# A change to a kernel

A Trainium2 kernel in raw Bass. Each change is traced through the code before it is run; then its result is given, and at the end why.

## The inputs

From the reference program:

~~~python
D_MODEL = 1024
BATCH = 1
SEQ = 256
DEPTH = 2
N_HEADS_A = 8
HEAD_DIM_A = 64
KV_LATENT = 256
IDX_HEADS = 8
IDX_DIM = 64
TOPK_MAX = 256
Q_BLOCK = 128
SSM_D_INNER = 1024
SSM_HEADS = 16
SSM_HEAD_DIM = SSM_D_INNER // SSM_HEADS
SSM_GROUPS = 2
SSM_STATE = 128
SSM_CONV = 4
SSM_CHUNK = 128
SC_WIDTH = D_MODEL
SC_CONV = 3
D_FF = -(-8 * D_MODEL // (3 * 256)) * 256
EPS = 1e-6
A_SIZES = (N_HEADS_A * HEAD_DIM_A, KV_LATENT, IDX_HEADS * IDX_DIM, IDX_DIM, IDX_HEADS)
B_SIZES = (SSM_D_INNER, SSM_D_INNER + 2 * SSM_GROUPS * SSM_STATE, SSM_HEADS)
D_IN_EVEN = sum(A_SIZES) + sum(B_SIZES)
D_OUT_EVEN = N_HEADS_A * HEAD_DIM_A + SSM_D_INNER
DEPTH_2 = 1
HEAD_DIM = 64
FOX_HEADS = 8
SWA_HEADS = 8
SWA_KV_HEADS = 2
SWA_GROUP = SWA_HEADS // SWA_KV_HEADS
WINDOW = 128
ROPE_THETA = 10000.0
N_GROUPS = 8
EXPERTS_PER_GROUP = 8
N_EXPERTS = N_GROUPS * EXPERTS_PER_GROUP
TOP_K = 2
D_EXPERT = D_MODEL // 2
MOE_BLOCK = 128
FOX_W = FOX_HEADS * HEAD_DIM
N_IN = sum(IN_SPLITS)
def setup_inputs(seed=0):
    out = dict(first_inputs(seed))
    for name, value in second_inputs(seed + 1).items():
        if name != "x":
            out[name + "_2"] = value
    return out
def setup_inputs(seed=0):
    import zlib
    import numpy as np
    out = dict(_drawn_inputs(seed))
    spreads = {}
    factors = {'l0_kv_norm': 5.283,
     'l1_ffn_norm': 3.944,
     'b_gate_2': 8.0,
     'attn_sinks_2': 5.156,
     'b_group_2': 8.0,
     'b_expert_2': 7.894,
     'l0_conv_b': 2.671,
     'l0_ssm_norm': 3.369}
    for name, (base, spread) in spreads.items():
        noise = np.random.default_rng([zlib.crc32(name.encode()), seed]).standard_normal(out[name].shape)
        drawn = base * np.exp(spread * noise) if base else spread * noise
        out[name] = __import__('jax').numpy.asarray(drawn.astype(out[name].dtype))
    for name, factor in factors.items():
        out[name] = (out[name] * factor).astype(out[name].dtype)
    return out
~~~

## The kernel

This version passes the check below. Parts that the changes do not touch are left out, as marked.

~~~python
from contextlib import ExitStack
import numpy as np
import concourse.bass as bass
from concourse import mybir
F32 = mybir.dt.float32
F32R = mybir.dt.float32r
I32 = mybir.dt.int32
ALU = mybir.AluOpType
ACT = mybir.ActivationFunctionType
AX_X = mybir.AxisListType.X
P = 128
T = 256
NT = T // P
D = 1024
KD = D // P
EPS = 1e-6
# ... lines 17 to 29 left out
N_GROUPS = 8
PER_GROUP = 8
N_EXPERTS = 64
D_EXPERT = 512
NE = D_EXPERT // P
CAP = 64
SLOTS = 6
SLOT = 4096
# ... lines 38 to 66 left out
        self.sem = {"act": act_drained, "dve": dve_drained}
# ... lines 68 to 88 left out
        for name, before in pairs:
# ... lines 90 to 112 left out
        drainer, _, k = self.info[name]
        return self.sem[drainer], k
    def bank_free(self, name):
        before = self.place[name][1]
        if before is None or before not in self.info:
# ... lines 118 to 124 left out
        self.last = [None] * SLOTS
        self.unit = {}
    def add(self, name, n_dma, release, slot=None):
        if slot is None:
            slot, self.next = self.next % SLOTS, self.next + 1
        before = self.last[slot]
        self.dmas[slot] += n_dma
        self.unit[name] = (slot, before, 16 * self.dmas[slot])
        self.last[slot] = release
# ... lines 134 to 137 left out
        slot, _, value = self.unit[name]
# ... lines 139 to 145 left out
    def add(self, name, words, release, at=None):
# ... lines 147 to 158 left out
        last = {}
# ... lines 160 to 165 left out
        self.eng, self.sem, self.base = eng, sem, 0
# ... lines 167 to 170 left out
def program(nc, d, out):
    with ExitStack() as ctx:
        def sb(name, shape, dt=F32):
            return ctx.enter_context(nc.sbuf_tensor(name, shape, dt))
        def sem(name):
            return ctx.enter_context(nc.semaphore(name))
# ... lines 177 to 180 left out
        norm_row = sb("norm_row", [P, D])
        stat = sb("stat", [P, STAT])
        w_router = sb("w_router", [P, KD, 72])
        with ExitStack() as float32_names:
            ring, xn, xnT, arena = [float32_names.enter_context(nc.sbuf_tensor(name, shape, F32)) for name, shape in (
# ... lines 186 to 199 left out
        def carve(*shape, of=arena):
            v = part(of, arena_at[0], shape)
            arena_at[0] += int(np.prod(shape))
            return v
# ... lines 204 to 207 left out
        def c(name, a=None, b=None):
            at, width = AT[name]
            a, b = (0, width) if a is None else (a, a + 1 if b is None else b)
            return small[:, at + a:at + b]
# ... lines 212 to 216 left out
        ss, mean, rstd = few(8, NT), few(8, NT), few(8, NT)
# ... lines 218 to 245 left out
        sp = few(7, NT * 16)
# ... lines 247 to 250 left out
        xn_lo_f = carve(KD, T, of=arena_r)
        XN_LO = {0: xn_r, 1: xn_r, 2: xn_lo_f, 3: xn_r, 4: xn_r}
        both_halves = stream_r[:, :].rearrange("p (i k t) -> p i k t", i=2, k=KD)
        sg_f, h_f, h_hi, h_lo = carve(2, T), carve(2, T), carve(2, T, of=arena_r), carve(2, T, of=arena_r)
        ffn_root, gate_n = arena[:, 0:T], part(arena, T, (2, T))
        ffn_squares = [arena[:, at:at + D] for at in (3 * T, 16 * T)]
        arena_at[0] = KD * T
        c_sb, cv, sc_conv = carve(2, T), carve(2, T + 2), carve(2, T)
        sc_hi, sc_lo = carve(KD, T, of=arena_r), carve(KD, T, of=arena_r)
        l1_root, l1_root2 = carve(T), carve(T)
        HIGH = [ARENA - FFN_WORDS * (i + 1) for i in range(FFN_RING)]
        arena_at[0] = shared - 4 * T
        sqT, skT, sv, fox_d = carve(4, T), carve(2, T), carve(NT, P), carve(2, 512)
        HIGH_OUT2 = [STREAM, 1024]
        mix_lo_2 = part(arena_r, arena_at[0], (KD, T))
        rope_x, rope_a, rope_b = carve(NT, 640), carve(640), carve(640)
        merged_hi, merged_lo = (part(arena_r, arena_at[0] + i * KD * T, (KD, T)) for i in range(2))
        squares_at = arena_at[0]
        gates = carve(2, KD, T)
        first_squares, second_squares = (part(arena, squares_at + i * NT * D, (NT, D)) for i in range(2))
        root4 = carve(T)
# ... lines 272 to 278 left out
        arena_at[0] = 0
        y_lo = carve(D, of=arena_r)
# ... lines 281 to 287 stand in the diff
        fold_g = part(w_router[:, :, :].rearrange("p a b -> p (a b)"), 0, (PER_GROUP, CAP))
        xg = part(xnT[:, :, :].rearrange("p k t -> p (k t)"), 0, (KD, CAP))
        y_hi = part(stream_r, KD * T + KD * P, (D,))
# ... lines 291 to 301 left out
        last_ss, last_m = few(NT, 2), few(NT)
        psum = ctx.enter_context(nc.psum_tensor("psum", [P, 8, 512], F32))
        small_in, row_in, router_in = sem("small_in"), sem("row_in"), sem("router_in")
# ... lines 305 to 313 left out
        squares, rstd_ready, xn_ready = sem("squares"), sem("rstd_ready"), sem("xn_ready")
# ... lines 315 to 341 left out
        m_gate_mm, m_sel_turned, m_selT, m_gate = sem("m_gate_mm"), sem("m_sel_turned"), sem("m_selT"), sem("m_gate")
        m_unit, m_silu, m_h = sem("m_unit"), sem("m_silu"), sem("m_h")
# ... lines 344 to 350 stand in the diff
        RES = [(tc, h) for tc in range(NT) for h in range(2)]
        def plan_norm(n):
# ... lines 353 to 388 left out
        def plan_out(name):
            for tc, h in RES:
# ... lines 391 to 479 left out
        for n, last, width, at in (("misc", "ik", N_MISC, HIGH_IN), ("iq", "iq1", 512, None), ("q", "q1", 512, None),
                                   ("xb0", "xb1", 512, HIGH_IN), ("kv", "v1", 0, None), ("xb1", "xb3", 512, None),
                                   ("xb2", "xb5", 512, HIGH_IN), ("z0", "z10", 512, None),
                                   ("z1", "z11", 512, None)):
# ... lines 484 to 490 left out
        def plan_rows(name, places):
            for i, at in enumerate(places):
                release = O.ready(f"{name}_11") if i == len(places) - 1 else part_release()
                W.add(f"{name}w{i}", 1, release)
                S.add(f"{name}w{i}", SLOT, release, at)
# ... lines 496 to 512 left out
        for i, (n, last, width) in enumerate((("fq", "fq1", 512), ("fk", "fk1", 512), ("fv", "fv1", 512),
# ... lines 514 to 517 left out
        for n in ("pf", "ps"):
            W.add(n, 1, O.ready(f"{n}3"))
            S.add(n, SLOT, O.ready(f"{n}3"))
        plan_rows("out2", HIGH_OUT2)
        MOE = [("w1", 0), ("w3", 0)]
        for e in range(1, PER_GROUP):
            MOE += [("w1", e), ("w3", e), ("w2", e - 1)]
# ... lines 525 to 535 stand in the diff
            -1 - (FIRST + i) % SLOTS for i in (4, 5)] + [X_ARENA[3]]
        assert len(X_PLACE) == X_SLOTS
        FFN1_DONE, FOX_BRANCH, SWA_BRANCH, FIRST_ROWS, LAST_ROWS = (
# ... lines 539 to 545 stand in the diff
        def x_dmas(i):
            return len(range(i, PASS, X_SLOTS))
        def x_sem(u):
            at = X_PLACE[u % X_SLOTS]
            if at < 0:
                return landed[-1 - at], 16 * W.dmas[-1 - at]
            return x_landed[X_ARENA.index(at)], 0
        LAST_BANK = (2, 3, 7, 0)
        BY_HALF = [(tc, h) for h in range(2) for tc in range(NT)]
        def bank(name):
            return psum[:, O.bank(name), :]
# ... lines 557 to 567 left out
        MISC_PART = [slice(i * 2 * N_MISC, (i + 1) * 2 * N_MISC) for i in range(4)]
        IQ_HALF = [slice(i * KD * 256, (i + 1) * KD * 256) for i in range(2)]
        NORMS = {0: 0, 1: 1, 2: 2, 3: 3, "first": 4, 4: 5, 5: 6, "last": 7}
# ... lines 571 to 575 left out
        H1_BANK, H3_BANK, Y_BANK, T_BANK, SMALL_BANK, XG_BANK, S_BANK = 0, 1, (4, 5), 6, 7, 3, (2, 3, 7, 4)
        def hi_lo_passes(x_hi, x_lo, u_hi, u_lo):
            return ((x_hi, u_hi), (x_hi, u_lo), (x_lo, u_hi))
        PREFETCH = MOE[:SLOTS]
        @block.sync
        def _(sp):
# ... lines 582 to 604 left out
            for i, at in enumerate(MISC_PART):
# ... lines 606 to 626 left out
            sp.dma_start(norm_row[:, :], d["final_norm"].to_broadcast([P, D])).then_inc(row_in, 16)
# ... lines 628 to 632 left out
            columns("sq", d["w_in2"][3])
            for i in range(2):
                columns(f"gf{i}", d["w_in2"][4 + i])
# ... lines 636 to 645 stand in the diff
            load("ps", (ring[:, W.slot("ps"), :], d["proj"][1]))
            rows("out2", d["out_w2"], 2)
            sp.wait_ge(x_final, NT)
            sp.dma_start(norm_row[:, :], d["moe_norm"].to_broadcast([P, D])).then_inc(row_in, 16)
            for u in range(1, X_SLOTS):
                sp.wait_ge(*X_FREE[u])
                expert_load(u, expert_of(u))
            sp.wait_ge(x_rows, NT)
            sp.dma_start(norm_row[:, :], d["final_norm2"].to_broadcast([P, D])).then_inc(row_in, 16)
            sp.wait_ge(r_pass, 1)
            passes = sp.value_load(passes_i[0:1, 0:1], min_val=1, max_val=T // CAP)
            with sp.Fori(0, passes) as p:
# ... lines 658 to 681 stand in the diff
            seen = [0]
            def begin(name):
                if O.bank_free(name):
# ... lines 685 to 697 left out
            def norm_T(n):
                for j in range(4):
                    begin(f"norm{n}_{j}")
                for tc in range(NT):
                    pe.wait_ge(xn_ready, tc + 1)
                    turn_rows(n, xn, tc)
            def residual_T(n, name):
                for j in range(4):
                    begin(f"norm{n}_{j}")
                for tc, h in RES:
# ... lines 708 to 719 left out
            def project(dst, n_norm, u, columns_of, width=P):
                for k in range(KD):
                    for i, (a, w) in enumerate(hi_lo_passes(xnT_r, XN_LO[n_norm], *u)):
# ... lines 723 to 744 left out
            def spread_root(n):
# ... lines 746 to 748 left out
                else:
                    pe.wait_ge(rstd_ready, NT * (NORMS[n] + 1))
# ... lines 751 to 1266 left out
            for tc, h in RES:
                begin(f"out2_{tc}{h}")
            for kc in range(4):
                last = out2_part(RES, (kc,))
            last.then_inc(part_used, 1)
            out2_part(RES[:3], (4, 5, 6, 7))
            out2_part(RES[3:], (4, 5))
            for tc, h in RES[:3]:
                turn_added(tc, h)
            out2_part(RES[3:], (6, 7))
# ... lines 1277 to 1289 left out
            mm(bank("rank")[:, 8:16], ones, g_hot[:, 0, :], start=True, stop=False)
            mm(bank("rank")[:, 8:16], strict, g_hot[:, 1, :], start=False, stop=True)
# ... lines 1292 to 1298 stand in the diff
                dst, w = H1_BANK if kind == "w1" else H3_BANK, x_slot(u)
                for k in range(KD):
                    side = k % 2 * CAP
                    last = mm(psum[side:side + CAP, dst, :], xg[:, k, :], w[:, k * D_EXPERT:(k + 1) * D_EXPERT],
                              start=(k < 2), stop=(k >= KD - 2), skip_group_check=True)
                last.then_inc(m_unit, 1)
            def fold(e, n):
                pe.wait_ge(m_raw, raws + (n * (2 * PER_GROUP) + (2 * e + 2)))
                if e == 0:
                    pe.wait_ge(m_gate, groups + (n + 1))
                else:
                    pe.wait_ge(m_h, experts + (n * PER_GROUP + e))
                for i in range(2):
                    turn = c("fold") if i == 0 else fold_g[:, e, :]
                    for j in range(NE):
                        last = mm(psum[:, T_BANK, (i * NE + j) * CAP:(i * NE + j + 1) * CAP],
# ... lines 1315 to 1332 stand in the diff
                last.then_inc(m_unit, 1)
            def gather(ready):
                pe.wait_ge(m_sel, ready)
                for k in range(KD):
                    for tc in range(NT):
                        last = mm(psum[:, XG_BANK, k * CAP:(k + 1) * CAP], xn[:, tc, k * P:(k + 1) * P], sel_g[:, tc, 0:CAP],
                                  start=(tc == 0), stop=(tc == NT - 1))
                last.then_inc(m_xg, 1)
            def gates_of():
                for tc in range(NT):
                    last = mm(psum[:, SMALL_BANK, 0:PER_GROUP], sel_g[:, tc, :], gate8[:, tc, :],
                              start=(tc == 0), stop=(tc == NT - 1))
                last.then_inc(m_gate_mm, 1)
            def turn_selection(n):
                pe.wait_ge(m_gate, groups + (n + 1))
                pe.wait_ge(m_scd, sent + (n * 4 + 2))
                for tc in range(NT):
                    last = nc.tensor.transpose(psum[:, SMALL_BANK, tc * P:(tc + 1) * P], sel_g[:, tc, :], ident)
                last.then_inc(m_sel_turned, 1)
            def send_back(n):
                for i, (tc, h) in enumerate(RES):
                    pe.wait_ge(m_y_lo, halves_out + (2 * n + h))
                    for part_y in (y_hi, y_lo):
                        last = mm(psum[:, S_BANK[i], :], sel_gT[:, tc * P:(tc + 1) * P],
                                  part_y[:, h * 512:(h + 1) * 512],
                                  start=(part_y is y_hi), stop=(part_y is y_lo))
                    last.then_inc(m_sc, 1)
            def residual_in_bank(i):
                tc, h = RES[i]
                mm(psum[:, LAST_BANK[i], :], ident, x[:, tc, h * 512:(h + 1) * 512], start=True, stop=False,
                   skip_group_check=True)
            def send_last(n):
                for h in range(2):
                    for part_y, ready in ((y_hi, (m_y_hi, halves_out + (2 * n + (h + 1)))),
                                          (y_lo, (m_y_lo, halves_out + (2 * n + (h + 2))))):
                        pe.wait_ge(*ready)
                        for tc in range(NT):
                            last = mm(psum[:, LAST_BANK[2 * tc + h], :], sel_gT[:, tc * P:(tc + 1) * P],
                                      part_y[:, h * 512:(h + 1) * 512], start=False, stop=(part_y is y_lo),
                                      skip_group_check=True)
                            if part_y is y_lo:
                                last.then_inc(m_sc, 1)
# ... lines 1375 to 1378 left out
            passes = pe.value_load(passes_i[0:1, 0:1], min_val=1, max_val=T // CAP)
            occupy(1)
            with pe.Fori(0, passes) as p:
                groups, experts = pe.snap(p * N_GROUPS), pe.snap(p * N_EXPERTS)
                raws, sent, halves_out = pe.snap(p * (2 * N_EXPERTS)), pe.snap(p * (4 * N_GROUPS)), pe.snap(p * (2 * N_GROUPS))
                landings = {k: pe.snap(p * (16 * k)) for k in sorted({x_dmas(i) for i in range(X_SLOTS)})}
                def unit_landed(u):
                    semaphore, before = x_sem(u)
                    return semaphore, landings[x_dmas(u % X_SLOTS)] + (before + 16 * (u // X_SLOTS + 1))
# ... lines 1388 to 1394 stand in the diff
                        else:
                            expert_in(u, n)
# ... lines 1397 to 1404 stand in the diff
                            turn_selection(n)
                        if at == GATHER_AT and not final:
                            pe.wait_ge(m_selT, groups + (n + 1))
                            gather(groups + (n + 2))
                            gates_of()
# ... lines 1410 to 1416 stand in the diff
                with pe.If(p + 1 < passes):
                    pe.wait_ge(m_scd, sent + (4 * N_GROUPS + 2))
                    gather(groups + (N_GROUPS + 1))
        @block.scalar
        def _(act):
            A = nc.scalar.activation
            def square(n, source, dump=(xn[:, 0, :], xn[:, 1, :])):
                for tc in range(NT):
                    act.wait_ge(*source(tc))
                    A(dump[tc], x[:, tc, :], ACT.Square, accum_out=ss[:, NORMS[n], tc:tc + 1]).then_inc(squares, 1)
            def added(name):
                return lambda tc: O.drained(f"{name}_{tc}1")
            def norm_T(n):
                for j in (0, 2):
                    act.wait_ge(*O.ready(f"norm{n}_{j}"))
                    for kk in range(2):
                        k = 2 * j + kk
                        last = A(xnT[:, k, :], bank(f"norm{n}_{j}")[:, kk * T:(kk + 1) * T], ACT.Copy, scale=c(GAIN[n], k))
                    last.then_inc(act_drained, 1)
            def norm_T_hi(n):
                for j in range(4):
                    act.wait_ge(*O.ready(f"norm{n}_{j}"))
                    for kk in range(2):
                        k = 2 * j + kk
                        last = A(xnT_r[:, k, :], bank(f"norm{n}_{j}")[:, kk * T:(kk + 1) * T], ACT.Copy, scale=gain(n, k))
                    last.then_inc(x_high, 1)
            def split(name):
# ... lines 1444 to 1447 left out
                A(hi, ring[:, W.slot(name), 0:hi.shape[-1]], ACT.Copy).then_inc(w_high, 1)
            def copy(name, dst, width=512, func=ACT.Copy):
# ... lines 1450 to 1479 left out
            def ffn(n, before, after):
# ... lines 1481 to 1485 left out
                with act.Fori(0, NF // FFN_RING) as i:
                    for b in range(FFN_RING):
                        nxt, slot = b + 2, FFN_SLOT[n][(b + 2) % FFN_RING]
                        act.wait_ge(landed[slot], i * 16 + W.landed(f"ffn{n}_{nxt}")[1])
                        A(arena_r[:, FFN_HIGH[n][nxt % FFN_RING]:][:, 0:FFN_WORDS], ring[:, slot, 0:FFN_WORDS],
                          ACT.Copy).then_inc(w_high, 1)
# ... lines 1492 to 1498 left out
            for i, at in enumerate(MISC_PART):
                act.wait_ge(*((misc_in[i], 16) if i < 3 else W.landed("misc")))
                A(high_half("misc")[:, at], ring[:, W.slot("misc"), at],
                  ACT.Copy).then_inc(misc_high if i < 3 else w_high, 1)
            norm_T_hi(0)
            for i, at in enumerate(IQ_HALF):
                act.wait_ge(*((iq_in, 16) if i == 0 else W.landed("iq")))
                A(high_half("iq")[:, at], ring[:, W.slot("iq"), at], ACT.Copy).then_inc(iq_high if i == 0 else w_high, 1)
# ... lines 1507 to 1509 left out
            for tc in range(NT):
                act.wait_ge(*O.drained(f"misc{tc}"))
                A(work[:, tc, :], ckv[:, tc, :], ACT.Square, accum_out=ss_kv[:, tc, :]).then_inc(kv_sq, 1)
# ... lines 1513 to 1527 left out
            A(sp[:, 1, :], sp[:, 0, :], ACT.Exp, scale=-1.0).then_inc(sp_exp, 1)
# ... lines 1529 to 1536 left out
            for j in range(6):
# ... lines 1538 to 1540 left out
                A(xp[:, j % 2, :, 3:259], bank2(f"xb{j}"), ACT.Copy).then_inc(act_drained, 1)
# ... lines 1542 to 1579 left out
            def group_hi(g):
                for j in (2 * g, 2 * g + 1):
                    act.wait_ge(*O.ready(f"yT{j}"))
                    for kk in range(2):
                        k = 2 * j + kk
                        last = A(mix_hi[:, 4 + k, :], bank(f"yT{j}")[:, kk * T:(kk + 1) * T], ACT.Copy,
                                 scale=c("ssm_norm", k))
# ... lines 1587 to 1636 left out
            A(f_u, f_tmp[:, 0, :], ACT.Exp, scale=-1.0).then_inc(f_exp, 1)
# ... lines 1638 to 1665 left out
            def square_row(n, tc):
                act.wait_ge(*O.drained(f"out2_{tc}1"))
                A(xn[:, tc, :], x[:, tc, :], ACT.Square, accum_out=ss[:, NORMS[n], tc:tc + 1]).then_inc(squares, 1)
            square_row(5, 0)
            for tc, h in RES[:3]:
                name = f"norm5_{tc}{h}"
                act.wait_ge(*O.ready(name))
                A(xnT[:, 4 * h:4 * h + 4, tc * P:(tc + 1) * P], bank(name).rearrange("p (k t) -> p k t", k=4),
                  ACT.Copy).then_inc(act_drained, 1)
# ... lines 1675 to 1680 left out
            passes = act.value_load(passes_i[0:1, 0:1], min_val=1, max_val=T // CAP)
            def gathered(ready):
                act.wait_ge(m_xg, ready)
                A(xg[:, :, :], psum[:, XG_BANK, :].rearrange("p (k c) -> p k c", k=KD), ACT.Copy).then_inc(m_xg_ready, 1)
            def selection(ready):
# ... lines 1686 to 1692 stand in the diff
            def hidden_silu(e, n):
                act.wait_ge(m_fold, experts + (n * PER_GROUP + (e + 1)))
                A(act_e.rearrange("p a b -> p (a b)"), psum[:, T_BANK, 0:NE * CAP], ACT.Silu).then_inc(m_silu, 1)
            def result_hi(i):
                A(y_hi[:, i * 512:(i + 1) * 512], psum[:, Y_BANK[i], :], ACT.Copy).then_inc(m_y_hi, 1)
# ... lines 1698 to 1708 stand in the diff
                            gathered(groups + (n + 2))
                    act.wait_ge(m_y_half, groups + (n + 1))
                    result_hi(0)
                    act.wait_ge(m_unit, units + (n + 1) * NM)
                    result_hi(1)
# ... lines 1714 to 1726 stand in the diff
            step = Steps(dve, dve_step)
            def drain(name, ins):
                ins.then_inc(dve_drained, 1)
# ... lines 1730 to 1743 left out
            def split_rows(name, i):
                if i == 0:
                    dve.wait_ge(*S.high(name))
                hi, slot, at = high_half(name).bitcast(F32), W.slot(name), slice(i * D, (i + 1) * D)
# ... lines 1748 to 1750 left out
            def norm_rows(n):
                for tc in range(NT):
                    dve.wait_ge(x_in[tc], 16)
                    dve.wait_ge(rstd_ready, tc + 1)
                    V.tensor_scalar(xn[:, tc, :], x[:, tc, :], rstd[:, NORMS[n], tc:tc + 1], None,
# ... lines 1756 to 1769 left out
            def scaled_norm(n, done, row):
                dve.wait_ge(row_in, row)
                for tc in range(NT):
                    dve.wait_ge(rstd_ready, NT * NORMS[n] + tc + 1)
# ... lines 1774 to 1862 left out
            def ffn(n, after):
# ... lines 1864 to 1866 left out
                def hidden(i, b, rows_read=None):
                    j, b = i * FFN_RING + (n * NF + b + 1), b % 2
                    gate, up = gu[b]
                    dve.wait_ge(ffn_in, j)
                    V.tensor_reduce(gate_n[:, b, :], gate.rearrange("p i t -> p t i"), AX_X, ALU.add).then_inc(gate_summed, 1)
                    dve.wait_ge(gate_summed, j)
                    V.tensor_tensor(gate_n[:, b, :], gate_n[:, b, :], ffn_root, ALU.mult).then_inc(ffn_scaled, 1)
                    V.tensor_reduce(h_f[:, b, :], up.rearrange("p i t -> p t i"), AX_X, ALU.add).then_inc(up_summed, 1)
                    dve.wait_ge(up_summed, j)
                    V.tensor_tensor(h_f[:, b, :], h_f[:, b, :], ffn_root, ALU.mult).then_inc(up_scaled, 1)
                    dve.wait_ge(up_scaled, j)
                    dve.wait_ge(ffn_silu, j)
                    V.tensor_tensor(h_f[:, b, :], sg_f[:, b, :], h_f[:, b, :], ALU.mult).then_inc(h_made, 1)
                    dve.wait_ge(h_made, j)
                    if rows_read:
                        dve.wait_ge(ffn_part, rows_read)
                    V.tensor_copy(h_hi[:, b, :], h_f[:, b, :]).then_inc(h_rounded, 1)
                    dve.wait_ge(h_rounded, j)
                    V.tensor_tensor(h_lo[:, b, :], h_f[:, b, :], h_hi[:, b, :].bitcast(F32), ALU.subtract).then_inc(ffn_h, 1)
# ... lines 1886 to 2093 left out
            dve.wait_ge(rstd_ready, NT * (NORMS[4] + 1))
            V.tensor_tensor(root12, rstd[:, NORMS["first"], :], rstd[:, NORMS[4], :], ALU.mult).then_inc(root12_ready, 1)
# ... lines 2096 to 2113 left out
            V.tensor_scalar(cosr[:, :, :], cosr[:, :, :], -1.0, float(np.pi / 2), ALU.mult, ALU.add).then_inc(angles, 1)
# ... lines 2115 to 2177 left out
            def row(tc):
                dve.wait_ge(rstd_ready, NT * NORMS[5] + tc + 1)
                V.scalar_tensor_tensor(xn[:, tc, :], x[:, tc, :], rstd[:, NORMS[5], tc:tc + 1], norm_row[:, :],
                                       ALU.mult, ALU.mult).then_inc(x_rows, 1)
            def logits(tc):
                name = f"router{tc}"
                dve.wait_ge(rstd_ready, NT * NORMS[5] + tc + 1)
                dve.wait_ge(*O.ready(name))
                drain(name, V.scalar_tensor_tensor(r_log[:, tc, :], bank(name)[:, 0:72], rstd[:, NORMS[5], tc:tc + 1],
# ... lines 2187 to 2189 left out
            dve.wait_ge(row_in, 32)
# ... lines 2191 to 2211 left out
            V.engine_nop().then_inc(m_sc, 4)
# ... lines 2213 to 2225 left out
            def select(group):
                for tc in range(NT):
                    last = V.tensor_scalar(sel_g[:, tc, :].rearrange("p (a b) -> p a b", a=2),
                                           c("iota").unsqueeze(1).to_broadcast([P, 2, CAP]), rank[:, tc:tc + 1],
# ... lines 2230 to 2232 left out
            step(V.tensor_scalar(passes_f, most, float(CAP), 1.0, ALU.is_gt, ALU.add))
            for full in range(2, T // CAP):
                step(V.scalar_tensor_tensor(passes_f, most, float(full * CAP), passes_f, ALU.is_gt, ALU.add))
# ... lines 2236 to 2240 left out
            def gates_in_fold(ready):
                dve.wait_ge(m_gate_mm, ready)
                V.tensor_tensor(fold_g[:, :, :], c("fold").unsqueeze(1).to_broadcast([P, PER_GROUP, CAP]),
                                psum[:, SMALL_BANK, 0:PER_GROUP].unsqueeze(2).to_broadcast([P, PER_GROUP, CAP]),
                                ALU.mult).then_inc(m_gate, 1)
            dve.wait_ge(m_xg, 1)
            V.tensor_copy(xg[:, :, :], psum[:, XG_BANK, :].rearrange("p (k c) -> p k c", k=KD)).then_inc(m_xg_ready, 1)
# ... lines 2248 to 2254 left out
            step(V.tensor_tensor(e_w2, e_w1, e_x, ALU.mult))
            step(V.tensor_tensor(e_hot1[:, :, :], e_hot1[:, :, :], per_token(e_w1, 8), ALU.mult))
            step(V.tensor_tensor(e_hot2[:, :, :], e_hot2[:, :, :], per_token(e_w2, 8), ALU.mult))
# ... lines 2258 to 2263 stand in the diff
                    part_x = x[:, tc, h * 512:(h + 1) * 512]
# ... lines 2265 to 2271 stand in the diff
                dve.wait_ge(m_y_hi, halves_out + (n * 2 + (i + 1)))
                V.tensor_tensor(y_lo[:, at], psum[:, Y_BANK[i], :], y_hi[:, at].bitcast(F32), ALU.subtract).then_inc(m_y_lo, 1)
            with dve.Fori(0, passes) as p:
                groups, experts = dve.snap(p * N_GROUPS), dve.snap(p * N_EXPERTS)
                sent, halves_out = dve.snap(p * (4 * N_GROUPS)), dve.snap(p * (2 * N_GROUPS))
                with dve.If(p > 0):
                    dve.wait_ge(m_sc, sent + 4)
                    for i, (tc, h) in enumerate(RES):
                        V.tensor_copy(x[:, tc, h * 512:(h + 1) * 512], psum[:, LAST_BANK[i], :]).then_inc(m_scd, 1)
                    dve.wait_ge(m_sel_turned, groups)
                    select(0)
# ... lines 2283 to 2292 stand in the diff
                            dve.wait_ge(m_sel_turned, groups + (n + 1))
                            if final:
                                V.tensor_scalar(rank, rank, float(CAP), None, ALU.subtract).then_inc(scaled_ready, 1)
                                dve.wait_ge(scaled_ready, p + (1 + NT))
                            else:
                                select(n + 1)
                        if at == GATHER_AT and not final:
                            gates_in_fold(groups + (n + 2))
# ... lines 2301 to 2314 stand in the diff
            step = Steps(pool, pool_step)
            def inverse_root(total_, mean_, out_, size, done):
                step(G.tensor_scalar(mean_, total_, 1.0 / size, EPS, ALU.mult, ALU.add))
                G.tensor_tensor(out_, mean_, c("half", 0), ALU.pow).then_inc(done, 1)
            def norm(n):
                for tc in range(NT):
                    r = NORMS[n]
                    pool.wait_ge(squares, NT * r + tc + 1)
                    inverse_root(ss[:, r, tc:tc + 1], mean[:, r, tc:tc + 1], rstd[:, r, tc:tc + 1], D, rstd_ready)
            def attention(kind):
                K = KINDS[kind]
                for u, (tc, at, heads, w) in enumerate(UNITS):
                    pool.wait_ge(sums_inverted, K * NU + u + 1)
                    for i in range(len(heads)):
                        col = at + i
                        pu = pr[:, u % 2, i * w:(i + 1) * w]
                        last = G.tensor_scalar(pu, pu, row_inv[:, K, col:col + 1], None, ALU.mult)
# ... lines 2332 to 2338 left out
            G.memset(xp[:, :, :, 0:3], 0.0).then_inc(pads_zero, 1)
            for j in range(6):
                pool.wait_ge(*O.drained(f"xb{j}"))
                for m in range(2):
                    ch = 2 * j + m
                    last = G.tensor_scalar(convT[:, ch, :], xp[:, j % 2, m, 3:259], c("conv_w", 3 * NX + ch), None, ALU.mult)
# ... lines 2345 to 2350 left out
            def decayed(i):
# ... lines 2352 to 2359 left out
                G.tensor_tensor(pT[:, i % 2, :].rearrange("p (a b) -> p a b", a=4),
                                pr[:, i % 2, :].rearrange("p (a b) -> p a b", a=4),
                                cbT[:, 2 * cc + hq // 2, :].unsqueeze(1).to_broadcast([P, 4, P]), ALU.mult).then_inc(ssm_w, 1)
            def skipped(tc):
                G.tensor_tensor(by_head(xs[:, tc, :]), by_head(xs[:, tc, :]), spread(c("Dskip")),
# ... lines 2365 to 2368 left out
            G.tensor_tensor(by_head(xdt_end[:, :]), by_head(xdt[:, 0, :]), spread(end_exp), ALU.mult).then_inc(xdt_end_ready, 1)
# ... lines 2370 to 2384 left out
            for tc in range(NT):
# ... lines 2386 to 2391 left out
                for a in range(2):
                    step(G.tensor_tensor(ra[:, :, a, :], v[:, :, a, :], co, ALU.mult))
                    step(G.tensor_tensor(rb[:, :, a, :], v[:, :, 1 - a, :], si, ALU.mult))
                step(G.tensor_tensor(v[:, :, 0, :], ra[:, :, 0, :], rb[:, :, 0, :], ALU.subtract))
                G.tensor_tensor(v[:, :, 1, :], ra[:, :, 1, :], rb[:, :, 1, :], ALU.add).then_inc(roped, 1)
# ... lines 2397 to 2399 left out
            pool.wait_ge(router_in, 32)
            for k in range(KD):
# ... lines 2402 to 2415 stand in the diff
def layout(i):
    def by_partition(w):
# ... lines 2418 to 2420 left out
    def ffn_units(gate, up, down):
        return np.concatenate([chunked(gate), chunked(up), down.reshape(NF, P, D)], axis=2)
# ... lines 2423 to 2426 left out
    def experts(w):
        return w.reshape(N_EXPERTS, -1, P, w.shape[-1]).transpose(0, 2, 1, 3).reshape(N_EXPERTS, P, SLOT)
# ... lines 2429 to 2435 left out
    parts = {
        "ident": q == kk, "tri": q <= kk, "strict": q < kk, "ones": np.ones((P, P)), "open": np.zeros((P, P)),
        "causal": causal, "band": np.where(kk > q, np.float32(0), neg), "causal2": causal, "causal_t": causal.T,
        "iota": all_rows(np.arange(CAP)), "fold": (np.arange(P)[:, None] % CAP) == np.arange(CAP)[None, :], "down8": all_rows(8 - np.arange(8)),
        "freq": all_rows(np.float32(10000.0) ** (-np.arange(32, dtype=np.float32) * np.float32(2) / np.float32(64))),
        "half": np.full((P, 8), -0.5),
# ... lines 2442 to 2453 left out
    for name, (at, width) in AT.items():
# ... lines 2455 to 2496 left out
~~~

## The check

Each version is built for the chip and then run in the instruction-level simulator with its race detector on. The run must end, and the outputs must be finite and agree with the reference within bounds. A version can fail by a data race, a semaphore race, a deadlock, NaN or inf, wrong values, a read of memory that it has not written, or a refusal by the build. The simulator fills memory that was never written with NaN and refuses most reads of bytes that still belong to an earlier tile.

## Change 1, to the kernel above

~~~diff
--- before.py
+++ after.py
@@ -281,7 +281,7 @@
         sel_g = carve(NT, P)
         sel_gT = carve(T, of=arena_r)
         h_raw = carve(2, 2, D_EXPERT)
-        act_e, hT = carve(NE, CAP), carve(NE, CAP)
+        act_e, hT = carve(NE, CAP), carve(2, NE, CAP)
         assert arena_at[0] <= 5120
         X_ARENA = (ARENA - SLOT, 5120, 5120 + SLOT, squares_at)
         assert squares_at >= 5120 + 2 * SLOT and squares_at + SLOT <= ARENA - SLOT
@@ -344,7 +344,8 @@
         m_raw, m_fold = sem("m_raw"), sem("m_fold")
         m_y_hi, m_y_lo, m_sc, m_scd = sem("m_y_hi"), sem("m_y_lo"), sem("m_sc"), sem("m_scd")
         out_ready, out_sent = sem("out_ready"), sem("out_sent")
-        m_y_half, last_half = sem("m_y_half"), sem("last_half")
+        m_y_half = sem("m_y_half")
+        late_landed = [sem(f"late_landed{i}") for i in range(3)]
         x_gained, out_scaled = sem("x_gained"), sem("out_scaled")
         O = PsumOrder(tile_ready, act_drained, dve_drained)
         SPLIT_NORMS = {0, 1, 2, 3, 4}
@@ -525,11 +526,16 @@
         MOE += [("w2", PER_GROUP - 1)]
         NM = len(MOE)
         assert NM == 3 * PER_GROUP
-        FOLD_AT = {MOE.index(("w1", e + 1)): e for e in range(PER_GROUP - 1)}
-        FOLD_AT[MOE.index(("w2", PER_GROUP - 2))] = PER_GROUP - 1
+        LAST_MOE = [m for m in MOE if m not in (("w2", 5), ("w2", 6), ("w2", 7))] + [("w2", 5), ("w2", 6), ("w2", 7)]
+        ORDERS = [MOE] * (N_GROUPS - 1) + [LAST_MOE]
+        UNIT = [m for order in ORDERS for m in order]
+        def folds_of(order, after_last):
+            at = {order.index(("w1", e + 1)): e for e in range(PER_GROUP - 1)}
+            at[order.index(after_last)] = PER_GROUP - 1
+            return at
+        FOLDS = [folds_of(MOE, ("w2", 6))] * (N_GROUPS - 1) + [folds_of(LAST_MOE, ("w2", 5))]
         SEND_AT, TURN_AT = 1, 3
         GATHER_AT = MOE.index(("w2", PER_GROUP - 2))
-        E7 = PER_GROUP - 1
         PASS = N_GROUPS * NM
         FIRST = W.next
         X_PLACE = [X_ARENA[0]] + [-1 - (FIRST + i) % SLOTS for i in range(4)] + [X_ARENA[1], X_ARENA[2]] + [
@@ -539,7 +545,9 @@
             O.ready("ffn1_11"), W.last[FIRST % SLOTS], W.last[(FIRST + 2) % SLOTS], W.last[(FIRST + 4) % SLOTS], O.ready("out2_11"))
         assert W.last[(FIRST + 5) % SLOTS] == LAST_ROWS and W.last[(FIRST + 3) % SLOTS] == SWA_BRANCH
         X_FREE = [FFN1_DONE, FOX_BRANCH, FOX_BRANCH, SWA_BRANCH, SWA_BRANCH, SWA_BRANCH, SWA_BRANCH, FIRST_ROWS, LAST_ROWS, LAST_ROWS]
-        LAST_UNIT = PASS - 1
+        Q = SLOT // 4
+        PIECES = {PASS - 2: [(0, 2 * Q), (2 * Q, 4 * Q)], PASS - 1: [(0, 2 * Q), (2 * Q, 3 * Q), (3 * Q, 4 * Q)]}
+        LATE = {(PASS - 2, 1): 0, (PASS - 1, 1): 1, (PASS - 1, 2): 2}
         def x_slot(u):
             at = X_PLACE[u % X_SLOTS]
             return ring[:, -1 - at, :] if at < 0 else arena[:, at:at + SLOT]
@@ -636,10 +644,10 @@
             for i in range(2):
                 columns(f"gs{i}", d["w_in2"][6 + i])
             def expert_load(u, expert):
-                kind = MOE[u % NM][0]
+                kind = UNIT[u][0]
                 sp.dma_start(x_slot(u), d[kind][expert]).then_inc(x_sem(u)[0], 16)
             def expert_of(u):
-                return u // NM * PER_GROUP + MOE[u % NM][1]
+                return u // NM * PER_GROUP + UNIT[u][1]
             sp.wait_ge(*X_FREE[0])
             expert_load(0, 0)
             load("pf", (ring[:, W.slot("pf"), :], d["proj"][0]))
@@ -658,24 +666,21 @@
                 units = sp.snap(p * PASS)
                 for u in range(X_SLOTS, PASS):
                     sp.wait_ge(m_unit, units + (u - X_SLOTS + 1))
-                    if u < LAST_UNIT:
+                    if u not in PIECES:
                         expert_load(u, expert_of(u))
                     else:
-                        for h in range(2):
-                            at = slice(h * SLOT // 2, (h + 1) * SLOT // 2)
-                            sp.dma_start(x_slot(u)[:, at], d["w2"][expert_of(u)][:, at]).then_inc(
-                                last_half if h else x_sem(u)[0], 16)
+                        for i, (a, b) in enumerate(PIECES[u]):
+                            sp.dma_start(x_slot(u)[:, a:b], d["w2"][expert_of(u)][:, a:b]).then_inc(
+                                late_landed[LATE[u, i]] if i else x_sem(u)[0], 16)
                 with sp.If(p + 1 < passes):
                     sp.wait_ge(m_unit, units + PASS)
                     for u in range(X_SLOTS):
                         expert_load(u, expert_of(u))
-            sp.wait_ge(out_ready, 2)
-            sp.dma_start(out[0:P, :], x[:, 0, :]).then_inc(out_sent, 16)
-            sp.wait_ge(out_ready, 3)
-            sp.dma_start(out[P:2 * P, 512:1024], x[:, 1, 512:1024]).then_inc(out_sent, 16)
-            sp.wait_ge(out_scaled, 1)
-            sp.dma_start(out[P:2 * P, 0:512], x[:, 1, 0:512]).then_inc(out_sent, 16)
-            sp.wait_ge(out_sent, 48)
+            for tc in range(NT):
+                sp.wait_ge(out_ready, tc + 1)
+                sp.wait_ge(out_scaled, tc + 1)
+                sp.dma_start(out[tc * P:(tc + 1) * P, :], x[:, tc, :]).then_inc(out_sent, 16)
+            sp.wait_ge(out_sent, 32)
         @block.tensor
         def _(pe):
             mm = nc.tensor.matmul
@@ -1292,7 +1297,7 @@
             mm(bank("rank")[:, 16:24], ones, g_hot[:, 0, :], start=True, stop=False)
             end("rank", mm(bank("rank")[:, 16:24], ones, g_hot[:, 1, :], start=False, stop=True))
             def expert_in(u, n):
-                kind, e = MOE[u % NM]
+                kind, e = UNIT[u]
                 pe.wait_ge(*unit_landed(u))
                 if e >= 1:
                     pe.wait_ge(m_raw, raws + ((u // NM) * (2 * PER_GROUP) + (2 * e - (1 if kind == "w1" else 0))))
@@ -1315,18 +1320,19 @@
                                   h_raw[:, e % 2, i, j * P:(j + 1) * P], turn, start=True, stop=True)
                 last.then_inc(m_fold, 1)
             def expert_out(u, n):
-                e = MOE[u % NM][1]
+                e = UNIT[u][1]
                 pe.wait_ge(*unit_landed(u))
                 pe.wait_ge(m_h, experts + (n * PER_GROUP + (e + 1)))
                 if e == 0:
                     pe.wait_ge(m_scd, sent + (n * 4 + 2))
                 w = x_slot(u)
                 for h in range(2):
-                    if u == LAST_UNIT and h == 1:
-                        pe.wait_ge(last_half, halves_out + 16)
                     for j in range(NE):
                         side, at = j % 2 * CAP, (h * NE + j) * 512
-                        last = mm(psum[side:side + CAP, Y_BANK[h], :], hT[:, j, :], w[:, at:at + 512],
+                        for i, (a, _) in enumerate(PIECES.get(u, ())):
+                            if i and a == at:
+                                pe.wait_ge(late_landed[LATE[u, i]], halves_out + 16)
+                        last = mm(psum[side:side + CAP, Y_BANK[h], :], hT[:, e % 2, j, :], w[:, at:at + 512],
                                   start=(e == 0 and j < 2), stop=(e == PER_GROUP - 1 and j >= NE - 2), skip_group_check=True)
                     if e == PER_GROUP - 1 and h == 0:
                         last.then_inc(m_y_half, 1)
@@ -1388,7 +1394,7 @@
                 for n in range(N_GROUPS):
                     final = n == N_GROUPS - 1
                     pe.wait_ge(m_xg_ready, groups + (n + 1))
-                    for at, (kind, e) in enumerate(MOE):
+                    for at, (kind, e) in enumerate(ORDERS[n]):
                         u = n * NM + at
                         if kind == "w2":
                             expert_out(u, n)
@@ -1397,8 +1403,8 @@
                         if n == 0 and at == 0:
                             pe.wait_ge(r_gate, 2)
                             gates_of()
-                        if at in FOLD_AT:
-                            fold(FOLD_AT[at], n)
+                        if at in FOLDS[n]:
+                            fold(FOLDS[n][at], n)
                         if at == SEND_AT and n > 0:
                             send_back(n)
                         if at == TURN_AT:
@@ -1410,7 +1416,7 @@
                         if final and at in (7, 10, 13):
                             pe.wait_ge(m_selT, groups + (n + 1))
                             residual_in_bank((at - 7) // 3)
-                        if final and at == GATHER_AT:
+                        if final and at == LAST_MOE.index(("w2", 5)):
                             residual_in_bank(3)
                     if final:
                         send_last(n)
@@ -1686,7 +1692,7 @@
                 act.wait_ge(m_sel_turned, ready)
                 A(sel_gT, psum[:, SMALL_BANK, 0:T], ACT.Copy).then_inc(m_selT, 1)
             def hidden_raw(u):
-                kind, e = MOE[u % NM]
+                kind, e = UNIT[u]
                 act.wait_ge(m_unit, units + (u + 1))
                 A(h_raw[:, e % 2, 0 if kind == "w1" else 1, :], psum[:, H1_BANK if kind == "w1" else H3_BANK, :],
                   ACT.Copy).then_inc(m_raw, 1)
@@ -1698,11 +1704,11 @@
             with act.Fori(0, passes) as p:
                 groups, experts, units = act.snap(p * N_GROUPS), act.snap(p * N_EXPERTS), act.snap(p * PASS)
                 for n in range(N_GROUPS):
-                    for at, (kind, e) in enumerate(MOE):
+                    for at, (kind, e) in enumerate(ORDERS[n]):
                         if kind != "w2":
                             hidden_raw(n * NM + at)
-                        if at in FOLD_AT:
-                            hidden_silu(FOLD_AT[at], n)
+                        if at in FOLDS[n]:
+                            hidden_silu(FOLDS[n][at], n)
                         if at == TURN_AT:
                             selection(groups + (n + 1))
                         if at == GATHER_AT and n < N_GROUPS - 1:
@@ -1714,13 +1720,14 @@
                 with act.If(p + 1 < passes):
                     gathered(groups + (N_GROUPS + 1))
             n = act.snap(passes * (4 * N_GROUPS))
-            for i, (tc, h) in enumerate(RES):
-                act.wait_ge(m_sc, n + (BY_HALF.index((tc, h)) + 1))
-                A(xn[:, tc, h * 512:(h + 1) * 512], psum[:, LAST_BANK[i], :], ACT.Square,
+            for i, (tc, h) in enumerate(BY_HALF):
+                act.wait_ge(m_sc, n + (i + 1))
+                A(xn[:, tc, h * 512:(h + 1) * 512], psum[:, LAST_BANK[2 * tc + h], :], ACT.Square,
                   accum_out=last_ss[:, tc, h:h + 1]).then_inc(squares, 1)
-            act.wait_ge(x_gained, 1)
-            act.wait_ge(rstd_ready, NT * NORMS["last"] + 2)
-            A(x[:, 1, 0:512], h_raw[:, 0, 0, :], ACT.Copy, scale=rstd[:, NORMS["last"], 1:2]).then_inc(out_scaled, 1)
+            for tc in range(NT):
+                act.wait_ge(x_gained, tc + 1)
+                act.wait_ge(rstd_ready, NT * NORMS["last"] + tc + 1)
+                A(x[:, tc, 0:512], h_raw[:, 0, tc, :], ACT.Copy, scale=rstd[:, NORMS["last"], tc:tc + 1]).then_inc(out_scaled, 1)
         @block.vector
         def _(dve):
             V = nc.vector
@@ -2258,6 +2265,8 @@
             V.tensor_tensor(gate8[:, :, :], e_hot1[:, :, :], e_hot2[:, :, :], ALU.add).then_inc(r_gate, 1)
             dve.wait_ge(r_pass, 1)
             passes = dve.value_load(passes_i[0:1, 0:1], min_val=1, max_val=T // CAP)
+            dve.wait_ge(row_in, 48)
+            step(V.tensor_scalar(norm_row[:, :], norm_row[:, :], float(D ** 0.5), None, ALU.mult))
             def add_back(n):
                 for i, (tc, h) in enumerate(RES):
                     dve.wait_ge(m_sc, sent + (n * 4 + (i + 1)))
@@ -2265,7 +2274,7 @@
                     V.tensor_tensor(part_x, part_x, psum[:, S_BANK[i], :], ALU.add).then_inc(m_scd, 1)
             def hidden(e, n):
                 dve.wait_ge(m_silu, experts + (n * PER_GROUP + (e + 1)))
-                V.tensor_tensor(hT[:, :, :], psum[:, T_BANK, NE * CAP:2 * NE * CAP].rearrange("p (a b) -> p a b", a=NE),
+                V.tensor_tensor(hT[:, e % 2, :, :], psum[:, T_BANK, NE * CAP:2 * NE * CAP].rearrange("p (a b) -> p a b", a=NE),
                                 act_e[:, :, :], ALU.mult).then_inc(m_h, 1)
             def result_lo(i, n):
                 at = slice(i * 512, (i + 1) * 512)
@@ -2283,10 +2292,10 @@
                 for n in range(N_GROUPS):
                     final = n == N_GROUPS - 1
                     for at in range(NM):
-                        if at in FOLD_AT:
+                        if at in FOLDS[n]:
                             if at == MOE.index(("w1", 1)) and n == 0:
                                 gates_in_fold(groups + 1)
-                            hidden(FOLD_AT[at], n)
+                            hidden(FOLDS[n][at], n)
                         if at == SEND_AT and n > 0:
                             add_back(n)
                         if at == TURN_AT + 1:
@@ -2301,14 +2310,16 @@
                     for i in range(2):
                         result_lo(i, n)
             last = NORMS["last"]
-            dve.wait_ge(row_in, 48)
-            dve.wait_ge(squares, NT * last + 3)
-            V.tensor_tensor(h_raw[:, 0, 0, :], psum[:, LAST_BANK[2], :], norm_row[:, 0:512], ALU.mult).then_inc(x_gained, 1)
-            for tc, h in ((0, 0), (0, 1), (1, 1)):
-                at = slice(h * 512, (h + 1) * 512)
+            n = dve.snap(passes * (4 * N_GROUPS))
+            def gained(tc):
+                dve.wait_ge(m_sc, n + (tc + 1))
+                V.tensor_tensor(h_raw[:, 0, tc, :], psum[:, LAST_BANK[2 * tc], :], norm_row[:, 0:512], ALU.mult).then_inc(x_gained, 1)
+            gained(0)
+            gained(1)
+            for tc in range(NT):
                 dve.wait_ge(rstd_ready, NT * last + tc + 1)
-                V.scalar_tensor_tensor(x[:, tc, at], psum[:, LAST_BANK[2 * tc + h], :], rstd[:, last, tc:tc + 1],
-                                       norm_row[:, at], ALU.mult, ALU.mult).then_inc(out_ready, 1)
+                V.scalar_tensor_tensor(x[:, tc, 512:1024], psum[:, LAST_BANK[2 * tc + 1], :], rstd[:, last, tc:tc + 1],
+                                       norm_row[:, 512:1024], ALU.mult, ALU.mult).then_inc(out_ready, 1)
         @block.gpsimd
         def _(pool):
             G = nc.gpsimd
@@ -2402,14 +2413,14 @@
                 last = G.tensor_scalar(w_router[:, k, :], w_router[:, k, :], c("moe_norm", k), None, ALU.mult)
             last.then_inc(router_gained, 1)
             norm(5)
+            r = NORMS["last"]
             for tc in range(NT):
-                r = NORMS["last"]
-                pool.wait_ge(squares, NT * r + 2 * tc + 1)
-                step(G.tensor_scalar(last_m[:, tc:tc + 1], last_ss[:, tc, 0:1], 1.0 / D, EPS, ALU.mult, ALU.add))
-                pool.wait_ge(squares, NT * r + 2 * tc + 2)
-                step(G.tensor_scalar(mean[:, r, tc:tc + 1], last_ss[:, tc, 1:2], 1.0 / D, last_m[:, tc:tc + 1], ALU.mult,
-                                     ALU.add))
-                G.tensor_tensor(rstd[:, r, tc:tc + 1], mean[:, r, tc:tc + 1], c("half", 0), ALU.pow).then_inc(rstd_ready, 1)
+                pool.wait_ge(squares, NT * r + tc + 1)
+                step(G.tensor_scalar(last_m[:, tc:tc + 1], last_ss[:, tc, 0:1], float(D * EPS), None, ALU.add))
+            for tc in range(NT):
+                pool.wait_ge(squares, NT * r + NT + tc + 1)
+                G.tensor_scalar(rstd[:, r, tc:tc + 1], last_ss[:, tc, 1:2], last_m[:, tc:tc + 1], -0.5, ALU.add,
+                                ALU.pow).then_inc(rstd_ready, 1)
 IN_NAMES = ["small", "x", "positions", "w_router", "in_w", "misc", "kv_up", "out_w0", "ffn0",
             "l1_in", "out_w1", "ffn1", "final_norm", "w_in2", "misc2", "proj", "out_w2",
             "moe_norm", "final_norm2", "w1", "w3", "w2"]
~~~

### Trace

1. Hunks in order.
- `hT` grows from (NE, CAP) to (2, NE, CAP).
- `last_half` becomes three `late_landed` semaphores.
- `LAST_MOE`, `ORDERS`, `UNIT` and `FOLDS` give the last group its own unit order.
- `PIECES` and `LATE` split the loads of units PASS-2 and PASS-1.
- sync: loads by `UNIT`, pieces, and two output DMAs instead of three.
- tensor: `UNIT`, `hT[:, e % 2]`, waits per piece, `residual_in_bank(3)` moved.
- scalar: fold order, squares in `BY_HALF` order, two scaled copies from `h_raw[:, 0, tc, :]`.
- vector: `norm_row` scaled by sqrt(D) early, `gained(0)` and `gained(1)` on `m_sc`, two final products.
- gpsimd: the last norm as `(ss1 + (ss0 + D*EPS)) ** -0.5`.

2. Space. From `arena_at[0] = 0`: `y_lo` 1024, `sel_g` 256, `sel_gT` 256, `h_raw` 2048, `act_e` 256, `hT` 512. The sum is 4352 words, under the asserted 5120, and `X_ARENA` begins at 5120. This closes.

3. Unit order. MOE has w1 e at 2+3(e-1), w3 e one later, w2 e-1 one later again; w2 7 is at 23. LAST_MOE agrees up to 18 (w3 6), then 19 w1 7, 20 w3 7, 21 w2 5, 22 w2 6, 23 w2 7. FOLDS of the last group is 2:0, 5:1, 8:2, 11:3, 14:4, 17:5, 19:6, 21:7. UNIT has 8*24 = 192 entries, which equals PASS.

4. Could `h_raw` be overwritten early at unit 19? ACT writes `h_raw[:, 1]` for e=7. Before that, ACT ran `hidden_silu(5)` at 17, which waits for `m_fold` of fold 5, the last reader of half 1. Closed.

5. Could `hT[:, 1]` be overwritten by hidden(7) while w2 5 reads it? PE issues `expert_out` for e=5 at 21, then fold(7). DVE waits `m_silu`, which follows `m_fold` of fold 7. The Trainium skill states that MATMULs complete in program order, so the reads are over. For hidden(6), writing half 0, the reader e=4 ran at unit 16, before fold 6 at 19. The out waits are `m_h` e+1 = 6, 7, 8, all met by earlier folds. There is no cycle: fold 7 needs `m_h` 7 and raw 16, both produced without unit 22.

6. Pieces. u=190 is w2 6 and u=191 is w2 7. Piece 0 increments `x_sem`, once per unit, so the `x_dmas` counts hold. Q=1024: a=2048 is h=1, j=0; a=3072 is h=1, j=2. Each `late_landed` gains 16 per pass, and `halves_out + 16` is 16p+16. The next pass's pieces wait `m_unit` of units ten earlier. Slots 0 and 1 stay consistent. Closed.

7. Does `residual_in_bank(3)` write bank 0 (H1) too early? At at=21, fold(7) comes first in the body and waits `m_raw` at 16 for the group, so w1 7 has been evacuated from bank 0. Closed.

8. `norm_row`. DVE now waits `row_in` 48 before its loop. Sync issues that DMA after `x_rows` NT, which DVE incremented earlier, and after `X_FREE` waits set by PE's out2 work. The increments are ordered 16, 32, 48. The factor is sqrt(1024) = 32, and (ss + D*EPS)^-0.5 * 32 equals (ss/D + EPS)^-0.5. The values agree.

9. Pool counts. ACT squares now run (0,0), (1,0), (0,1), (1,1). Pool waits NT*r+1 and +2 for the h=0 sums, +3 and +4 for the h=1 sums. `last_m` is written through `step`. These indices match, and `rstd_ready` still gains two.

10. The tail's `m_sc` values. The nop adds 4; each pass adds 7*4 in `send_back` and 4 in `send_last`. Before the last pass's `send_last` the total is 32*passes, so `n + 1` to `n + 4` name the banks of BY_HALF in turn: 2, 7, 3, 0. The data of bank 2 is ready for both readers at n+1.

11. Who reads bank 2 then? ACT: `act.wait_ge(m_sc, n + (i + 1))` with i=0, then `A(xn[:, 0, 0:512], psum[:, LAST_BANK[0], :], ACT.Square, ...)`. DVE: `dve.wait_ge(m_sc, n + (tc + 1))` with tc=0, then `V.tensor_tensor(h_raw[:, 0, 0, :], psum[:, LAST_BANK[0], :], norm_row[:, 0:512], ...)`. Both are released by one increment, and both stream 512 columns over 128 partitions of bank 2.

12. Is there any other order between the two reads? The old code had `dve.wait_ge(squares, NT * last + 3)` before its one gained product. In RES order, square 3 is (1,0), exactly the ACT read of the same bank. That wait is gone. DVE's preceding waits belong to its loop (`m_y_hi`) and do not follow these squares. ACT waits `x_gained` only after all four squares. Hence nothing orders the pair. At tc=1 both wait n+2 and read bank 7; again no edge exists, though DVE may be late or early.

13. Does read against read count? The Trainium skill's PSUM page says two engines on one bank and quadrant at the same time raise PSUM_COLLISION, with reads against reads included, and that the colliding readers mostly get wrong data. The bank is the whole 2 KiB and all quadrants are used.

14. Remaining tail places. The h=1 products wait `rstd_ready` tc+1, which follows that bank's square (squares NT*r+NT+tc+1), so banks 3 and 0 are ordered. `h_raw[:, 0]` was last read by fold 6, before `m_sc`. ACT's copy waits `x_gained` and `rstd_ready`. The output DMAs wait for both halves; `out_sent` 32 matches two DMAs.

15. Weighing. Order, slots, counts and arithmetic all close. The unordered ScalarE and VectorE reads of banks 2 and 7 remain, released by the same semaphore value and so almost certain to overlap. The forecast is a PSUM bank conflict, reported as a data race; the residual doubt is whether the detector counts two reads.

Verdict before the run: it fails with a data race (chance of passing: 14 in 100).

### Result

The version was refused by the build.

~~~text
AssertionError: tensor_scalar on nc.gpsimd: op0=add and op1=pow must each be one of bypass, add, subtract, mult, max, min, is_equal, is_gt, is_ge, is_le, is_lt, the Pool engine's TENSOR_SCALAR op set (neuron-cc: NCC_IXCG966 "Instruction engine check failed (Pool)"; a bit-vector op pair is a Vector-engine-only form there, NCC_IBIR766). not_equal and the bit-vector ops run on nc.vector.tensor_scalar; divide, pow, mod and abs_max on neither engine's tensor_scalar
  line 2505, in kernel: program(nc, d, out)
  line 2323, in program: @block.gpsimd
  line 2422, in _: G.tensor_scalar(rstd[:, r, tc:tc + 1], last_ss[:, tc, 1:2], last_m[:, tc:tc + 1], -0.5, ALU.add,
~~~

## Trying a fix

The build refuses a `G.tensor_scalar` whose `op1` is `ALU.pow`: the message lists the Pool engine's allowed operations for this form, and `pow` is not one. Line 2422 is the new final norm, which the change folded into one add-then-pow; steps 8 and 9 checked only its arithmetic and counts. The old tail, like `inverse_root`, took the power by `G.tensor_tensor` with `c("half", 0)`, a form the build accepts. The repair must split the sum from the power, with `step` ordering them, and keep `D * EPS` and one `rstd_ready` per row. No other printed Pool `tensor_scalar` uses `pow`. The refusal came before any run, so the unordered reads of banks 2 and 7 in steps 11 to 13 stand; waiting for the matching `squares` in `gained` orders them.

~~~diff
--- before.py
+++ after.py
@@ -2311,7 +2311,6 @@
                         result_lo(i, n)
             last = NORMS["last"]
-            n = dve.snap(passes * (4 * N_GROUPS))
             def gained(tc):
-                dve.wait_ge(m_sc, n + (tc + 1))
+                dve.wait_ge(squares, NT * last + tc + 1)
                 V.tensor_tensor(h_raw[:, 0, tc, :], psum[:, LAST_BANK[2 * tc], :], norm_row[:, 0:512], ALU.mult).then_inc(x_gained, 1)
             gained(0)
@@ -2420,6 +2419,6 @@
             for tc in range(NT):
                 pool.wait_ge(squares, NT * r + NT + tc + 1)
-                G.tensor_scalar(rstd[:, r, tc:tc + 1], last_ss[:, tc, 1:2], last_m[:, tc:tc + 1], -0.5, ALU.add,
-                                ALU.pow).then_inc(rstd_ready, 1)
+                step(G.tensor_scalar(mean[:, r, tc:tc + 1], last_ss[:, tc, 1:2], last_m[:, tc:tc + 1], None, ALU.add))
+                G.tensor_tensor(rstd[:, r, tc:tc + 1], mean[:, r, tc:tc + 1], c("half", 0), ALU.pow).then_inc(rstd_ready, 1)
 IN_NAMES = ["small", "x", "positions", "w_router", "in_w", "misc", "kv_up", "out_w0", "ffn0",
             "l1_in", "out_w1", "ffn1", "final_norm", "w_in2", "misc2", "proj", "out_w2",
~~~

Both Pool operations now have forms that the printed kernel already uses, and `mean` at the last norm's row is free. `step` orders the sum before the power, and `rstd_ready` still gains two. ACT issues all four squares before it waits for `x_gained`, so the new wait of DVE closes no cycle, and each square follows its `m_sc`. The remaining risk is a second fault in the new unit order or the load pieces, hidden so far by the refusal. Chance of passing: 85 in 100.

The patched version passed the check.

The run confirms that the split sum and power build and that the patched version's values, order and counts pass; it was not run on a chip. The patch cures the refusal and keeps the factor `D ** 0.5` and the early `norm_row` scaling. It gives up the one-instruction root, and the overlap of `gained` with the square of the same bank. No run tested the `squares` wait alone, so its need for the check is not proven. That `step` orders the sum before the power rests on the body of `Steps`, which is left out; the printed `inverse_root` uses `step` in the same way.

## Why change 1 failed

The rule that decides the case is the message's own: it restricts both operations of a Pool `tensor_scalar` to a fixed set. The assertion is raised while `program` traces the gpsimd block, so nothing was simulated.

Before the change, the tail's `tensor_scalar` held only `mult` and `add`, and the power stood in its own instruction with a constant column as the exponent.

On a chip. The build refuses this version, so no program exists and nothing reaches a chip.

The trace in hindsight. What step 9 states holds, but it stops short: it checked the Pool wait counts and the `step` around `last_m`. The algebra was checked in step 8, not in step 9, and neither step asked whether the fused instruction is legal. Step 15 then forecast a data race, the wrong kind of failure. The signal was printed: the removed lines and `inverse_root` both spend a separate instruction on the power, although a `tensor_scalar` takes an immediate.

Steps 10 to 12 recount correctly, and they decide the second hazard: ACT and DVE are released together on banks 2 and 7. The refusal came first, so no run showed whether the check reports two such reads. In the patched version `gained` waits for `squares` at 15 and 16, the ACT squares of those two banks.

To carry over. When a change adds a Pool `tensor_scalar` or alters its ops, check each op against the set that the engine's `tensor_scalar` accepts before checking the algebra. A refusal by the build comes ahead of any race found in the same version.
